# A change to a kernel

A Trainium2 kernel in raw Bass. Each change is traced through the code before it is run; then its result is given, and at the end why.

## The inputs

From the reference program:

~~~python
D_MODEL = 1024
BATCH = 1
SEQ = 512
DEPTH = 2
CHUNK = 64
Q_BLOCK = 128
D_MIX = D_MODEL
N_GROUPS = 4
GROUP_WIDTH = D_MIX // N_GROUPS
HEAD_DIM = 64
GROUP_HEADS = GROUP_WIDTH // HEAD_DIM
MLA_Q_LORA = D_MODEL // 4
MLA_KV_LORA = D_MODEL // 8
MLA_NOPE = HEAD_DIM
MLA_ROPE = HEAD_DIM // 2
MLA_V = HEAD_DIM
ROPE_BASE = 10000.0
DIFF_QK = HEAD_DIM // 2
IDX_HEADS = 8
IDX_DIM = 32
TOPK_MAX = 256
CONV_WIDTH = 3
NUM_BUCKETS = 32
MAX_DISTANCE = 128
N_BIAS_HEADS = 2 * GROUP_HEADS + GROUP_HEADS
NORM_EPS = 1e-6
NEG = -1e30
IN_COLS = sum(w for _, w in IN_SPLITS)
DEPTH_2 = 1
MIX_WIDTH = D_MODEL
N_HEADS = MIX_WIDTH // HEAD_DIM
N_HEADS_B = N_HEADS // 4
N_HEADS_A = N_HEADS - N_HEADS_B
WIDTH_A = N_HEADS_A * HEAD_DIM
WIDTH_B = N_HEADS_B * HEAD_DIM
DILATED_PATTERNS = ((128, 1), (512, 4), (2048, 16))
DIL_BLOCK = 128
MOBA_BLOCK = 256
MOBA_TOPK = 3
MOBA_QCHUNK = 64
N_MEM = 256
CROSS_HEADS = 4
CROSS_HEAD_DIM = D_MODEL // CROSS_HEADS
REL_BUCKETS = 32
def setup_inputs(seed=0):
    out = dict(first_inputs(seed))
    for name, value in second_inputs(seed + 1).items():
        if name != "x":
            out[name + "_2"] = value
    return out
def setup_inputs(seed=0):
    import zlib
    import numpy as np
    out = dict(_drawn_inputs(seed))
    spreads = {}
    factors = {'mla_qa_g': 8.0,
     'mla_kva_g': 7.48,
     'g_out_b_2': 3.321,
     'g_cross_2': 8.0,
     'g_mem_2': 8.0,
     'g_ffn2_2': 3.751}
    for name, (base, spread) in spreads.items():
        noise = np.random.default_rng([zlib.crc32(name.encode()), seed]).standard_normal(out[name].shape)
        drawn = base * np.exp(spread * noise) if base else spread * noise
        out[name] = __import__('jax').numpy.asarray(drawn.astype(out[name].dtype))
    for name, factor in factors.items():
        out[name] = (out[name] * factor).astype(out[name].dtype)
    return out
~~~

## The kernel

This version passes the check below. Parts that the changes do not touch are left out, as marked.

~~~python
from contextlib import ExitStack
import numpy as np
import concourse.bass as bass
from concourse import mybir
P = 128
S = 512
D = 1024
KC = D // P
NT = S // P
NQB = S // P
DEPTH = 2
CHUNK = 64
TOPK = S // 4
D_FF = 2816
FC = D_FF // P
# ... lines 16 to 37 left out
G_FFN1, G_MIX, G_OUT, G_CROSS, G_MEM, G_FFN2, G_FINAL, G_FIRST = range(0, 64, 8)
# ... lines 39 to 57 left out
FFN_JOBS = 2 * FC + KC
# ... lines 59 to 72 left out
FINAL_JOB = FFN2_JOB + FFN_JOBS
# ... lines 74 to 83 left out
R_NORM, R_LATENT, R_SUBLN, LAYER_ROOTS = 0, 1, 2, 3
R_FIRST, R_MIX, R_MEM, R_HEADS, R_CROSS, R_FFN2, R_FINAL = range(DEPTH * LAYER_ROOTS, DEPTH * LAYER_ROOTS + 7)
N_FIRST, N_MIX, N_CROSS, N_FFN2, N_FINAL = range(DEPTH, DEPTH + 5)
# ... lines 87 to 115 left out
def build(nc, x, wstream, params, gains, tab1, tab2, hot1, hot2, rope, ident_in, mem, lines1, lines2, out):
    ctx = ExitStack()
    with ctx:
# ... lines 119 to 123 left out
        def over(name, of, shape, word=0):
            return nc.alloc_sbuf_tensor_at(name, shape, F32, offset=place[of] + 4 * word)
        def sem(name):
            return ctx.enter_context(nc.semaphore(name))
        def bank(name):
            return ctx.enter_context(nc.psum_tensor(name, [P, S], F32))
        proj = [bank("proj0"), bank("proj1")]
        score = [bank("score0"), bank("score1")]
        turned = [bank("turned0"), bank("turned1")]
        opsum = [bank("o0"), bank("o1")]
# ... lines 134 to 136 left out
        xT = sb("xT", [P, KC, S])
        hhi = sb("hhi", [P, KC, S])
        hlo = sb("hlo", [P, KC, S])
        yT = sb("yT", [P, KC, S])
        ylo = over("ylo", "yT", [P, KC, S])
        R = sb("R", [P, S])
        ident = sb("ident", [P, P])
# ... lines 144 to 149 left out
        ms = sb("ms", [P, 16])
        prob = sb("prob", [P, 4, S])
# ... lines 152 to 156 left out
        pT = sb("pT", [P, 2, S])
        tanh = sb("tanh", [P, 2, S])
        tmp = sb("tmp", [P, 2, S])
# ... lines 160 to 171 left out
        bias1 = view(N_B1 + 1, S)
        qidxT, kidxT, widx = view(2, S), view(S), view(NT, 8)
        qA, kA, krope = view(4, S), view(4, S), view(2, S)
        ropes = view(2, S)
        cqn, ckvn = qidxT, kidxT
        bqT, bkT, cqT, ckT = view(2, S), view(2, S), view(2, S), view(2, S)
        vA, vBC = view(NT, 4 * HD), view(NT, 8 * HD)
        dBC = view(4, S)
        dB, dC = dBC[:, 0:2, :], dBC[:, 2:4, :]
        dU = tmp
        index = view(NQB - 1, S)
        relu = dBC
        cbias = view(4, S)
# ... lines 185 to 194 left out
        bias2 = view(N_B2 + 1, S)
        qT2, kT2, v2 = view(2, S), view(2, S), view(2, S)
# ... lines 197 to 200 left out
        o2sq = memnat[:, :, 0:S]
        ckT2, cv2, cqT2 = view(KC, MEM), view(2, D), view(KC, S)
        at[0] = at2
        onat = view(NT, D)
        assert ARENA - 2 * FC * S >= B2_EARLY * S
        inner_hi = over("inner_hi", "arena", [P, FC, S], ARENA - 2 * FC * S)
        inner_lo = over("inner_lo", "arena", [P, FC, S], ARENA - FC * S)
# ... lines 208 to 211 left out
        x_loaded, consts_loaded, par_loaded = sem("x_loaded"), sem("consts_loaded"), sem("par_loaded")
# ... lines 213 to 216 left out
        job_done = sem("job_done")
        job_free = [sem("job_free0"), sem("job_free1")]
        sq_ready, sq_added, sum_done = sem("sq_ready"), sem("sq_added"), sem("sum_done")
        mean_ready, root_ready = sem("mean_ready"), sem("root_ready")
# ... lines 221 to 238 left out
        turn_done, turn_out, pv_done = sem("turn_done"), sem("turn_out"), sem("pv_done")
        o_free = [sem("o_free0"), sem("o_free1")]
        oBsq_ready, y_done = sem("oBsq_ready"), sem("y_done")
        y_hi, y_ready = sem("y_hi"), sem("y_ready")
        ffn_step, inner_done, inner_split = sem("ffn_step"), sem("inner_done"), sem("inner_split")
        inner_ready = sem("inner_ready")
# ... lines 245 to 251 stand in the diff
        def sqg_of(c):
            return sqg[0 if c == 0 else 4 if c == KC - 1 else 1 + (c - 1) % 3]
        GATE_JOB = list(range(J_GAB, J_GAB + 4)) + list(range(J_GCD, J_GCD + 4))
        SPREAD_NO = {r: 2 * DEPTH + n for n, r in enumerate((R_FIRST, R_MIX, R_HEADS, R_CROSS, R_FFN2))}
        spread = [tmp[:, :, :].rearrange("p a b -> p (a b)").rearrange("p (a b) -> p a b", b=P),
# ... lines 257 to 263 left out
        def wait_out(eng, L, *jobs):
            for j in jobs:
                eng.wait_ge(job_free[bank_of(j)], uses(L, j) + 1)
        def wait_out2(eng, *jobs):
            for j in jobs:
                eng.wait_ge(job_free[j % 2], j // 2 + 1)
        def slot_used(eng, n):
            for at, j0, parts in ((FFN1_AT, FFN1_JOB, 0), (FFN2_AT, FFN2_JOB, 2 * KC)):
                if at <= n < at + 2 * FC:
                    eng.wait_ge(job_done, j0 + n - at + 1)
                    return
                m = n - at - 2 * FC
                if 0 <= m < 3 * KC:
                    if m % 3 < 2:
                        eng.wait_ge(part_done, parts + m // 3 * 2 + m % 3 + 1)
                    else:
                        eng.wait_ge(job_done, j0 + 2 * FC + m // 3 + 1)
                    return
            if n < KV_AT:
                what = (("Q", "K", "VT")[(n - PAIR_AT) % 3], (n - PAIR_AT) // 3)
            elif n < MIXOUT_AT:
                what = ("KV", n - KV_AT)
            else:
                what = (("OUT", "CQ", "CO")[(n - MIXOUT_AT) // KC], (n - MIXOUT_AT) % KC)
# ... lines 288 to 293 stand in the diff
            for n, (tab, hot, heads) in enumerate(((tab1, hot1, N_B1), (tab2, hot2, N_B2))):
                sp.dma_start(tabbuf[0:34, n, 0:heads], tab).then_inc(tab_loaded[n], 16)
                sp.dma_start(hotbuf[0:34, n, :], hot).then_inc(tab_loaded[n], 16)
            sp.wait_ge(x_loaded, 16 * NT)
            for s in range(RING):
                sp.dma_start(ring[:, s, :], wstream[s]).then_inc(wload[s], 16)
            for n, (heads, lines) in enumerate(((N_B1, lines1), (N_B2, lines2))):
                wait_out2(sp, BIAS_JOB + 2 * n, BIAS_JOB + 2 * n + 1)
                sp.dma_start(lines, linebuf[0:heads, n, :]).then_inc(line_saved, 16)
            sp.wait_ge(line_saved, 32)
            sp.wait_ge(job_done, PRE_JOBS)
            for h in range(N_B1):
                sp.dma_start(bias1[:, h, :], bass.AP(lines1.tensor, h * FW, [[1, P], [1, S]])).then_inc(bias1_loaded, 16)
            sp.dma_start(ropes[HD:HD + 32, :, :], rope).then_inc(bias1_loaded, 16)
            def load(n, s):
                src = wstream[n] if isinstance(n, int) else wstream[bass.ds(n, 1)].rearrange("a p n -> p (a n)")
                sp.dma_start(ring[:, s, :], src).then_inc(wload[s], 16)
            with sp.Fori(0, DEPTH) as L:
                for i in range(LAYER_SLOTS):
                    sp.wait_ge(job_done, layer_job(L, SLOT_JOB[i]) + 1)
                    load(L * LAYER_SLOTS + (i + RING), i % RING)
            def load2(first, last):
                for n in range(first, last):
                    if n + RING < N_SLOTS:
                        slot_used(sp, n)
                        load(n + RING, n % RING)
            def load_ffn(n0, j0):
                with sp.Fori(0, FC // 2) as i:
                    for s in range(4):
                        sp.wait_ge(job_done, i * 4 + (j0 + s + 1))
                        load(i * 4 + (n0 + s + RING), s)
                load2(n0 + 2 * FC, n0 + FFN_SLOTS)
            def load_bias2(heads):
                for h in heads:
                    sp.dma_start(bias2[:, h, :], bass.AP(lines2.tensor, h * FW, [[1, P], [1, S]])).then_inc(bias2_loaded, 16)
            load_bias2(range(B2_EARLY))
            load_ffn(FFN1_AT, FFN1_JOB)
            sp.wait_ge(job_done, FFN1_JOB + FFN_JOBS)
            load_bias2(range(B2_EARLY, N_B2))
# ... lines 333 to 338 stand in the diff
            pool.memset(halves[:, :], 0.0).then_inc(ones_set, 1)
            pool.memset(mhalf[:, :], -0.5).then_inc(ones_set, 1)
            pool.wait_ge(ones_set, 3)
            pool.memset(halves[0:HD, 0:1], 1.0).then_inc(ones_set, 1)
            pool.memset(halves[HD:P, 1:2], 1.0).then_inc(ones_set, 1)
            def root(n):
                pool.tensor_tensor(ms[:, 0:n], ms[:, 0:n], mhalf[:, 0:n], ALU.pow).then_inc(root_ready, 1)
# ... lines 346 to 367 left out
            def layer(L):
                pool.wait_ge(krope_moved, L + 1)
                pool.tensor_tensor(krope[HD:HD + 32, 0, :], krope[HD:HD + 32, 0, :], ropes[HD:HD + 32, 0, :], ALU.mult)\
                    .then_inc(krope_step, 1)
                pool.tensor_tensor(krope[HD:HD + 32, 1, :], krope[HD:HD + 32, 1, :], ropes[HD:HD + 32, 1, :], ALU.mult)\
# ... lines 373 to 393 left out
            with pool.Fori(0, DEPTH - 1) as L:
# ... lines 395 to 397 left out
            layer(DEPTH - 1)
# ... lines 399 to 430 left out
            add_squares(N_FINAL)
            norm_root(len(SPREAD_NO) + 2 * DEPTH)
        @block.tensor
        def _(pe):
            for n, heads in enumerate((N_B1, N_B2)):
                pe.wait_ge(tab_loaded[n], 32)
                for half in range(2):
                    j = BIAS_JOB + 2 * n + half
                    if j >= 2:
                        pe.wait_ge(job_free[j % 2], j // 2)
# ... lines 441 to 445 left out
            for c in range(KC):
                j = XT_JOB + c
                pe.wait_ge(job_free[j % 2], j // 2)
# ... lines 449 to 459 left out
            def norm_sum(n):
# ... lines 461 to 463 left out
                add_squares(turned[0], 0, sq_last).then_inc(sum_done, 1)
# ... lines 465 to 469 left out
            def norm_spread(r):
                pe.wait_ge(spread_ready, r + 1)
                spread_roots(turned[1], spread[0]).then_inc(spread_done, 1)
# ... lines 473 to 496 left out
            with pe.Fori(0, DEPTH) as L:
                def bank_free(j):
                    pe.wait_ge(job_free[bank_of(j)], uses(L, j))
# ... lines 500 to 556 left out
                spread_roots(turned[0], spread[0][:, NT:2 * NT, :]).then_inc(spread_done, 1)
# ... lines 558 to 583 left out
                def scores(a):
# ... lines 585 to 602 left out
                    pe.matmul(score[b][:, 0:W], lhsT, rhs, start=True, stop=True).then_inc(score_done, 1)
# ... lines 604 to 627 left out
                def fill(a):
                    if a in FILL:
                        in_job(FILL[a])
                    if a == SUB_SUM:
                        for pair in range(2):
# ... lines 633 to 635 left out
                            add_squares(proj[bank_of(j)], 0, oBsq[:, pair, :], True, weights=halves[:, :]).then_inc(job_done, 1)
# ... lines 637 to 652 left out
            def bank2(j):
                pe.wait_ge(job_free[j % 2], j // 2)
                return proj[j % 2]
# ... lines 656 to 659 left out
            def h_there(norm):
                def there(k):
                    if k == SUM_CHUNK:
                        norm_sum(norm)
                        if norm == N_FIRST:
# ... lines 665 to 667 left out
                            add_squares(turned[0], NT, sqg_of(KC - 1)).then_inc(sumg_done, 1)
                    pe.wait_ge(h_ready, H_OF[norm] * KC + k + 1)
                return there
            def ffn(j0, n0, norm, r):
                s0 = low_no(n0)
                def up_jobs(i, first=False):
                    for s in range(4):
                        j = j0 + s
                        pe.wait_ge(job_free[j % 2], i * 2 + j // 2)
                        pe.wait_ge(lo_ready, i * 4 + (s0 + s + 1))
                        products(proj[j % 2][:, :], s, s % 2, range(KC), hhi, hlo, chunk_of,
                                 there=h_there(norm) if first and s == 0 else None).then_inc(job_done, 1)
                        if first and s == 0:
                            norm_spread(r)
                            if r == R_FIRST:
                                spread_roots(turned[0], spread[0][:, NT:2 * NT, :]).then_inc(R1_ready, 1)
                up_jobs(0, True)
                with pe.Fori(1, FC // 2) as i:
                    up_jobs(i)
                j1, s1 = j0 + 2 * FC, s0 + 2 * FC
                with pe.Fori(0, 2) as i:
                    for c in range(4):
                        j = j1 + c
                        pe.wait_ge(job_free[j % 2], i * 2 + j // 2)
                        for u in range(3):
                            s = 3 * c + u
                            pe.wait_ge(lo_ready, i * 12 + (s1 + s + 1))
                            blocks = range(8 * u, min(8 * u + 8, FC))
                            if c == 0:
                                pe.wait_ge(inner_ready, (r != R_FIRST) * FC + blocks[-1] + 1)
                            products(proj[j % 2][:, :], s % RING, s % 2, blocks, inner_hi, inner_lo, chunk_of,
                                     first=(u == 0), last=(u == 2)).then_inc(job_done if u == 2 else part_done, 1)
# ... lines 700 to 726 left out
            def scores2(a):
# ... lines 728 to 732 left out
                pe.matmul(score[a % 2][:, 0:width(qb)], qT2[h * HD:(h + 1) * HD, pair % 2, qb * P:(qb + 1) * P],
                          kT2[h * HD:(h + 1) * HD, pair % 2, 0:width(qb)], start=True, stop=True).then_inc(score_done, 1)
            def turn2(g, kbs):
                pe.wait_ge(turn_out, GR2 + g - 1)
                pe.wait_ge(diag_ready, SM2 + g + 1)
                for kb in range(kbs):
                    mm = pe.matmul(turned[g % 2][:, kb * P:(kb + 1) * P], prob[:, g % 4, kb * P:(kb + 1) * P],
                                   diag[:, g % 4, :], start=True, stop=True)
                mm.then_inc(turn_done, 1)
            def pv2(g):
# ... lines 743 to 746 left out
                for kb in range(qb + 1):
                    at_v = kb * P + h * HD
                    mm = pe.matmul(opsum[pair % 2][h * HD:(h + 1) * HD, qb * P:(qb + 1) * P], v2[:, pair % 2, at_v:at_v + HD],
                                   pT[:, g % 2, kb * P:(kb + 1) * P], start=(kb == 0), stop=(kb == qb))
                mm.then_inc(pv_done, 1)
            def kv_job(n):
                j = MIX_JOB["KV", n]
                b = bank2(j)
# ... lines 755 to 778 left out
            add_squares(turned[0], 0, o2sq[:, 0, :], True)
            pe.wait_ge(o2sq_ready, KC - 1)
            add_squares(turned[0], NT, o2sq[:, 1, :])
            pe.wait_ge(o2sq_ready, KC)
            add_squares(turned[0], NT, sq[:, 0, :]).then_inc(o2sum_done, 1)
# ... lines 784 to 786 left out
            spread_roots(turned[1], spread[0][:, 0:NT, :])
            spread_roots(turned[0], spread[0][:, NT:2 * NT, :]).then_inc(spread_done, 1)
# ... lines 789 to 793 left out
            out_jobs("OUT", MIXOUT_AT, KC * DEPTH)
# ... lines 795 to 799 left out
            def scores3(a):
# ... lines 801 to 803 left out
                for i in range(2):
                    mm = pe.matmul(score[a % 2][:, 0:MEM], cqT2[:, 2 * h + i, qb * P:(qb + 1) * P], ckT2[:, 2 * h + i, :],
                                   start=(i == 0), stop=(i == 1))
                mm.then_inc(score_done, 1)
            def pv3(g):
                h, qb = g // 4, g % 4
                pe.wait_ge(turn_out, GR2 + 64 + g + 1)
                for i in range(2):
                    if qb == 0:
                        pe.wait_ge(o_free[i], (PR2 + 8) // 2 + h)
                    for kb in range(2):
                        mm = pe.matmul(opsum[i][:, qb * P:(qb + 1) * P], cv2[:, kb, (2 * h + i) * P:(2 * h + i + 1) * P],
                                       pT[:, g % 2, kb * P:(kb + 1) * P], start=(kb == 0), stop=(kb == 1))
                mm.then_inc(pv_done, 1)
            attend(range(16), [(a, [a]) for a in range(16)], scores3, lambda g: turn2(64 + g, 2), pv3, lambda a: None)
            out_jobs("CO", CO_AT, KC * (DEPTH + 1))
# ... lines 820 to 833 stand in the diff
                act.dma_start(xnat[:, t, :], x[t * P:(t + 1) * P, :]).then_inc(x_loaded, 16)
            act.dma_start(ident[:, :], ident_in).then_inc(consts_loaded, 16)
            act.dma_start(gain[:, :], gains).then_inc(consts_loaded, 16)
            act.dma_start(par[:, :], params[0]).then_inc(par_loaded, 16)
            for n, heads in enumerate((N_B1, N_B2)):
                for half in range(2):
                    j = BIAS_JOB + 2 * n + half
                    act.wait_ge(job_done, j + 1)
                    act.activation(linebuf[0:heads, n, half * (FW // 2):(half + 1) * (FW // 2)],
                                   proj[j % 2][0:heads, 0:FW // 2], ACT.Copy, scale=-1.0).then_inc(job_free[j % 2], 1)
            def square(n, c):
                if 3 <= c < KC - 1:
                    act.wait_ge(sq_added, n * (KC - 2) + max(1, c - 3))
                act.activation(sq[:, c % 3, :] if c < KC - 1 else sq_last, xT[:, c, :], ACT.Square).then_inc(sq_ready, 1)
            def high(src, dst, ready, scale=1.0):
                act.activation(rounded(dst), src, ACT.Copy, scale=scale).then_inc(ready, 1)
            def make_high(s, h, half=None):
                if half is None:
                    high(ring[:, s, :], whi[:, h, :], hi_ready)
                elif half == 0:
                    act.activation(rounded(whi[:, h, 0:SLOT // 2]), ring[:, s, 0:SLOT // 2], ACT.Copy)
                else:
                    high(ring[:, s, SLOT // 2:SLOT], whi[:, h, SLOT // 2:SLOT], hi_ready)
            def make_high2(n, half=None):
                if half != 1:
                    act.wait_ge(wload[n % RING], 16 * (n // RING + 1))
                    slot_used(act, n - 2)
                make_high(n % RING, n % 2, half)
            def high_h(gain_of, n, last_there, second):
                for c in range(KC):
# ... lines 864 to 868 left out
                    high(xT[:, c, :], hhi[:, c, :], hh_ready, gain_of(c))
            def copy_R(spreads):
                act.wait_ge(spread_done, spreads)
                act.activation(R[:, :], turned[1][:, :], ACT.Copy).then_inc(R_ready, 1)
            def softmax_exp(n, i, W):
                act.wait_ge(min_ready, n)
                act.activation(prob[:, i, 0:W], prob[:, i, 0:W], ACT.Exp, bias=negmax[:, i:i + 1], scale=-1.0,
                               accum_out=rowsum[:, i:i + 1]).then_inc(exp_ready, 1)
            def copy_turned(g, W, turns, pvs):
# ... lines 878 to 880 left out
                act.activation(pT[:, g, 0:W], turned[g][:, 0:W], ACT.Copy).then_inc(turn_out, 1)
# ... lines 882 to 886 left out
            with act.Fori(0, DEPTH) as L:
                def take(j):
                    act.wait_ge(job_done, layer_job(L, j) + 1)
                    return proj[bank_of(j)]
                def copy(j, dst, scale=1.0, cols=S):
                    src = take(j)
                    act.activation(dst, src[:, 0:cols], ACT.Copy, scale=scale).then_inc(job_free[bank_of(j)], 1)
                def prepare_after(j, half=None):
                    for i in PREP[j]:
                        if half != 1:
# ... lines 897 to 899 left out
                        make_high(i % RING, i % 2, half)
                act.wait_ge(par_loaded, L * 16 + 16)
# ... lines 902 to 911 left out
                act.activation(krope[HD:HD + 32, 1, :], krope[HD + 32:P, 1, :], ACT.Copy).then_inc(krope_moved, 1)
                prepare_after(J_KROPE)
                copy(J_WIDX, widx[:, :, :].rearrange("p t h -> p (t h)"), cols=8 * NT)
                for n in range(IDX_UNITS):
# ... lines 916 to 919 left out
                    act.activation(relu[:, n % 4, 0:width(qb)], score[n % 2][:, 0:width(qb)], ACT.Relu).then_inc(relu_ready, 1)
# ... lines 921 to 926 left out
                for j in range(J_VT[0], J_GAB):
                    if j in J_VT:
                        prepare_after(j)
                    else:
                        n = J_VN.index(j)
                        src = take(j)
                        act.activation(vBC[:, :, n * P:(n + 1) * P], src[:, :].rearrange("p (t c) -> p t c", c=P), ACT.Copy)\
                            .then_inc(job_free[bank_of(j)], 1)
                def gate(n):
# ... lines 936 to 938 left out
                    act.activation(tanh[:, n % 2, :], yT[:, n, :], ACT.Tanh, scale=0.5).then_inc(tanh_ready, 1)
# ... lines 940 to 945 left out
                for h in range(4):
                    src = take(J_UQ + h)
                    act.activation(qA[0:96, h, :], src[0:96, :], ACT.Copy, scale=-(96 ** -0.5))
                    act.activation(swq[HD:HD + 32, h, :], src[96:P, :], ACT.Copy, scale=-(96 ** -0.5)).then_inc(job_free[bank_of(J_UQ + h)], 1)
                for pair in range(2):
                    src = take(J_UK + pair)
                    act.activation(kA[0:HD, 2 * pair, :], src[0:HD, :], ACT.Copy)
                    act.activation(kA[0:HD, 2 * pair + 1, :], src[HD:P, :], ACT.Copy).then_inc(job_free[bank_of(J_UK + pair)], 1)
                for half in range(2):
                    src = take(J_UV + half)
                    act.activation(vA[:, 2 * half:2 * half + 2, :], src[:, :].rearrange("p (t c) -> p t c", c=256), ACT.Copy)\
                        .then_inc(job_free[bank_of(J_UV + half)], 1)
# ... lines 958 to 986 left out
                act.dma_start(par[:, :], params[bass.ds(L + 1, 1)].rearrange("a p n -> p (a n)")).then_inc(par_loaded, 16)
# ... lines 988 to 1009 left out
            def ffn(j0, n0, f, norm):
                def up_jobs(i):
                    for s in range(2):
                        j = j0 + 2 * s
                        prepare_up(i, 2 * s)
                        act.wait_ge(job_free[j % 2], i * 2 + (j // 2 + 1))
                        act.activation(tanh[:, s, :], tmp[:, s, :], ACT.Tanh, scale=0.5).then_inc(tanh_ready, 1)
                        prepare_up(i, 2 * s + 1)
                        act.wait_ge(inner_done, i * 2 + (f * FC + s + 1))
                        act.activation(rounded(inner_hi[:, bass.ds(i * 2 + s, 1), :].rearrange("p a n -> p (a n)")
                                               if not isinstance(i, int) else inner_hi[:, 2 * i + s, :]),
                                       tmp[:, s, :], ACT.Copy).then_inc(inner_split, 1)
                def prepare_up(i, s):
                    act.wait_ge(wload[(s + 2) % RING], i * 16 + 16 * ((n0 + s + 2) // RING + 1))
                    act.wait_ge(job_done, i * 4 + (j0 + s + 1))
                    make_high((s + 2) % RING, s % 2)
                up_jobs(0)
                with act.Fori(1, FC // 2) as i:
                    up_jobs(i)
                for t in range(3 * KC):
                    n = n0 + 2 * FC + t + 2
                    if n < min(n0 + FFN_SLOTS + 1, N_SLOTS):
                        make_high2(n)
                    if t % 3 == 2:
                        c = t // 3
                        if c < KC - 1:
                            wait_out2(act, j0 + 2 * FC + c)
                            square(norm, c)
            ffn(FFN1_JOB, FFN1_AT, 0, N_MIX)
# ... lines 1039 to 1041 left out
            def kv_copy(n):
                j = MIX_JOB["KV", n]
                act.wait_ge(job_done, j + 1)
                if n < KC:
                    dst, src = ckT2[:, n, :], proj[j % 2][:, 0:MEM]
                else:
                    dst = cv2[:, :, (n - KC) * P:(n - KC + 1) * P]
                    src = proj[j % 2][:, 0:MEM].rearrange("p (t c) -> p t c", c=P)
                act.activation(dst, src, ACT.Copy).then_inc(job_free[j % 2], 1)
            def after_mix(what, n, half=None):
                j = MIX_JOB[what, n]
                if what in ("Q", "K", "VT"):
                    if slot_after(what, n) < KV_AT:
                        make_high2(slot_after(what, n), half)
                    return
                if half == 1:
# ... lines 1058 to 1060 left out
                if what == "MT":
                    act.wait_ge(job_done, j + 1)
                    act.activation(memT[:, n, :], proj[j % 2][:, 0:MEM], ACT.Copy).then_inc(job_free[j % 2], 1)
                    wait_out2(act, j)
                    act.activation(memsq[:, n, :], memT[:, n, :], ACT.Square).then_inc(memsq_ready, 1)
                if what == "VN":
# ... lines 1067 to 1069 left out
                    act.activation(v2[:, n % 2, :], proj[j % 2][:, :], ACT.Copy).then_inc(job_free[j % 2], 1)
            for what in MIX_ORDER[:4 + KC]:
                after_mix(*what)
            def square_heads(c, to):
                act.wait_ge(o_free[c % 2], (PR2 + c) // 2 + 1)
                act.activation(to, yT[:, c, :], ACT.Square).then_inc(o2sq_ready, 1)
            for a in range(64 + LOOK + 2):
# ... lines 1077 to 1081 left out
                for half in range(2):
                    if a - 1 - half in MIX_FILL:
                        after_mix(*MIX_FILL[a - 1 - half], half)
# ... lines 1085 to 1090 left out
            def high_y2(c):
                high(yT[:, c, :], hhi[:, c, :], y_hi)
# ... lines 1093 to 1124 left out
                        high_y2(2 * h + i)
            out_jobs("CO", CO_AT, N_FFN2)
            high_h(lambda c: gain[:, G_FFN2 + c:G_FFN2 + c + 1], N_FFN2, lambda: wait_out2(act, MIX_JOB["CO", KC - 1]),
                   lambda: make_high2(FFN2_AT + 1))
            copy_R(SPREAD_NO[R_FFN2] + 1)
            ffn(FFN2_JOB, FFN2_AT, 1, N_FINAL)
# ... lines 1131 to 1146 stand in the diff
                dve.wait_ge(hi_ready, count)
                dve.tensor_tensor(rounded(wlo[:, s, :]), ring[:, s, :], whi[:, h, :], ALU.subtract).then_inc(lo_ready, 1)
            def make_low2(n):
                make_low(n % RING, n % 2, split_no(n) + 1)
            def low_h(h8, c, gain_ap):
                dve.wait_ge(hh_ready, h8 + (c + 1))
                dve.scalar_tensor_tensor(rounded(hlo[:, c, :]), xT[:, c, :], gain_ap, hhi[:, c, :], ALU.mult, ALU.subtract)\
                    .then_inc(h_ready, 1)
            def low_y(count, c):
                dve.wait_ge(y_hi, count)
                dve.tensor_tensor(rounded(ylo[:, c, :]), yT[:, c, :], hhi[:, c, :], ALU.subtract).then_inc(y_ready, 1)
            def mean_squares(src, parts):
                for to, src_at, n, size in parts:
                    ins = dve.tensor_scalar(ms[:, to:to + n], src[:, src_at:src_at + n], 1.0 / size, EPS, ALU.mult, ALU.add)
                return ins
            def spread_diag(r, to, columns):
                dve.wait_ge(root_ready, r + 1)
                for i, c in enumerate(columns):
                    ins = dve.tensor_scalar(to[:, i, :], ident[:, :], ms[:, c:c + 1], None, ALU.mult)
                return ins
            def norm(n, h8, r, gain_of, second):
                for c in range(SUM_CHUNK + 1):
                    low_h(h8, c, gain_of(c))
                dve.wait_ge(sum_done, n + 1)
                mean_squares(turned[0], ((0, 0, NT, D),)).then_inc(mean_ready, 1)
                for c in range(SUM_CHUNK + 1, KC):
                    low_h(h8, c, gain_of(c))
# ... lines 1174 to 1185 left out
            def row_diag(n, i, extra=None):
                dve.wait_ge(rrow_ready, n)
                if extra is None:
                    dve.tensor_scalar(diag[:, i, :], ident[:, :], rrow[:, i:i + 1], None, ALU.mult).then_inc(diag_ready, 1)
                else:
                    dve.tensor_scalar(diag[:, i, :], ident[:, :], rrow[:, i:i + 1], extra, ALU.mult, ALU.mult)\
                        .then_inc(diag_ready, 1)
            def residual(j_done, j, c, scale):
                dve.wait_ge(job_done, j_done)
                dve.scalar_tensor_tensor(xT[:, c, :], proj[j % 2][:, :], scale, xT[:, c, :], ALU.mult, ALU.add)\
                    .then_inc(job_free[j % 2], 1)
            def scaled(dst, src, factors, scale=1.0):
                if scale == 1.0:
                    return dve.tensor_tensor(dst, src, factors, ALU.mult)
                return dve.scalar_tensor_tensor(dst, src, scale, factors, ALU.mult, ALU.mult)
            for c in range(KC):
                j = XT_JOB + c
                dve.wait_ge(job_done, j + 1)
                dve.tensor_copy(xT[:, c, :], proj[j % 2][:, :]).then_inc(job_free[j % 2], 1)
            dve.wait_ge(consts_loaded, 16 * 2)
            dve.tensor_tensor(gain2[:, :], gain[:, G_FIRST:G_FIRST + KC], gain[:, G_FFN1:G_FFN1 + KC], ALU.mult)\
                .then_inc(gain2_ready, 1)
            make_low(0, 0, 1)
            with dve.Fori(0, DEPTH) as L:
# ... lines 1210 to 1214 left out
                def take(j):
                    dve.wait_ge(job_done, layer_job(L, j) + 1)
                    return proj[bank_of(j)]
                def out_of(j, dst, scale=1.0):
                    scaled(dst, take(j)[:, :], R[:, :], scale).then_inc(job_free[bank_of(j)], 1)
                dve.wait_ge(par_loaded, L * 16 + 16)
                norm(L, L * KC, L * LAYER_ROOTS + R_NORM, lambda c: par[:, P_NORM + c:P_NORM + c + 1],
                     lambda: make_low(1, 1, L * LAYER_SPLIT + 2))
                for i in range(2):
                    a = P_LAM + 64 * i
                    dve.tensor_tensor_reduce(lamtmp[:, 32 * i:32 * i + 32],
                                             par[:, a:a + 32], par[:, a + 32:a + 64], 1.0, 0.0,
                                             ALU.mult, ALU.add, lam[:, i:i + 1]).then_inc(lam_step, 1)
# ... lines 1228 to 1234 left out
                scaled(krope[HD + 32:P, 1, :], src[HD + 32:P, :], R[HD + 32:P, :]).then_inc(job_free[bank_of(J_KROPE)], 1)
                prepare_after(J_KROPE)
                wait_out(dve, L, J_WIDX)
                for n in range(IDX_UNITS):
# ... lines 1239 to 1242 left out
                    if h == 0:
                        dve.tensor_scalar(index[:, qb - 1, 0:W], relu[:, n % 4, 0:W], w, None, ALU.mult).then_inc(idx_added, 1)
                    else:
                        dve.wait_ge(idx_added, L * IDX_UNITS + (n - 2))
                        dve.scalar_tensor_tensor(index[:, qb - 1, 0:W], relu[:, n % 4, 0:W], w, index[:, qb - 1, 0:W],
                                                 ALU.mult, ALU.add).then_inc(idx_added, 1)
# ... lines 1249 to 1278 left out
                mean_squares(turned[0], ((0, 0, NT, 256), (NT, NT, NT, 128))).then_inc(mean_ready, 1)
# ... lines 1280 to 1302 left out
                for qb in range(1, NQB):
                    dve.wait_ge(topk_step, L * steps + (steps - 3 + qb))
                    dve.tensor_scalar(index[:, qb - 1, 0:width(qb)], index[:, qb - 1, 0:width(qb)], TAKEN / 2, NEG,
                                      ALU.is_gt, ALU.mult).then_inc(mask_ready, 1)
                dve.wait_ge(lam_exp, L + 1)
                dve.tensor_tensor(lam[:, 4:5], lam[:, 3:4], lam[:, 2:3], ALU.subtract).then_inc(lam_ready, 1)
                dve.tensor_tensor(lam[:, 6:7], par[:, P_SUBLN:P_SUBLN + 1], par[:, P_LCOMP:P_LCOMP + 1], ALU.mult).then_inc(lam_ready, 1)
# ... lines 1310 to 1313 left out
                for h in range(4):
                    wait_out(dve, L, J_UQ + h)
                    dve.tensor_tensor(qA[r, h, :], qA[r, h, :], ropes[r, 0, :], ALU.mult).then_inc(rope_step, 1)
                    dve.tensor_tensor(swq[r, h, :], swq[r, h, :], ropes[r, 1, :], ALU.mult).then_inc(rope_step, 1)
# ... lines 1318 to 1330 left out
                def o_out(pair6):
                    branch, pair = pair6 // 2, pair6 % 2
                    dve.wait_ge(pv_done, L * LAYER_GR + 8 * (pair6 + 1))
                    if branch == 1:
                        dve.tensor_copy(oB[:, pair, :], opsum[pair6 % 2][:, :]).then_inc(o_free[pair6 % 2], 1)
                    else:
                        c = 2 * branch + pair
                        dve.wait_ge(gate_ready, L * 8 + (c + 1))
                        dve.tensor_tensor(yT[:, c, :], opsum[pair6 % 2][:, :], yT[:, c, :], ALU.mult)\
                            .then_inc(o_free[pair6 % 2], 1)
                def conv(j, part):
# ... lines 1342 to 1344 left out
                    if part == 0:
                        out_of(j, dU[:, i, :])
                        wait_out(dve, L, j)
                        dve.tensor_tensor(dU[:, i, :], dU[:, i, :], dC[:, i, :], ALU.mult).then_inc(conv_step, 1)
                    if part == 1:
                        dve.wait_ge(conv_step, s0 + 1)
                        dve.tensor_scalar(dC[:, i, :], dU[:, i, :], w[2], None, ALU.mult).then_inc(conv_step, 1)
                    if part in (1, 2):
                        late = part
                        dve.wait_ge(conv_step, s0 + (1 + late))
                        dve.scalar_tensor_tensor(dC[:, i, late:S], dU[:, i, 0:S - late], w[2 - late], dC[:, i, late:S],
                                                 ALU.mult, ALU.add).then_inc(conv_step, 1)
                    if part == 3:
                        dve.wait_ge(conv_step, s0 + 4)
                        dve.tensor_tensor(dC[:, i, :], dC[:, i, :], dB[:, i, :], ALU.mult).then_inc(conv_step, 1)
                        dve.wait_ge(gate_ready, L * 8 + (6 + i + 1))
                        dve.wait_ge(conv_step, s0 + 5)
                        dve.tensor_tensor(yT[:, 6 + i, :], dC[:, i, :], yT[:, 6 + i, :], ALU.mult).then_inc(y_done, 1)
# ... lines 1363 to 1366 left out
                for a in range(LAST_STEP):
# ... lines 1368 to 1373 left out
                    if a < LAYER_SM:
                        row_min(a % 4, width(UNITS[a][2]), score[a % 2], bias_of(a))
# ... lines 1376 to 1389 left out
                    if a == SUB_MEAN:
                        for pair in range(2):
                            ins = mean_squares(take(J_SUBLN + pair), ((8 * pair, 0, 2 * NT, HD),))
                            ins.then_inc(job_free[bank_of(J_SUBLN + pair)], 1)
# ... lines 1394 to 1398 left out
                    if a == SUB_OUT:
                        for pair in range(2):
                            j = J_SUBLN + 2 + pair
                            dve.scalar_tensor_tensor(oB[:, pair, :], oB[:, pair, :], lam[:, 6:7], take(j)[:, :],
                                                     ALU.mult, ALU.mult).then_inc(job_free[bank_of(j)], 1)
                            wait_out(dve, L, j)
                            dve.wait_ge(gate_ready, L * 8 + (2 + pair + 1))
                            dve.tensor_tensor(yT[:, 2 + pair, :], oB[:, pair, :], yT[:, 2 + pair, :], ALU.mult).then_inc(y_done, 1)
                    for n, c in enumerate(Y_ORDER):
                        if Y_STEP[c] + 1 == a:
                            low_y(L * KC + (n + 1), c)
                for c in range(KC):
                    residual(layer_job(L, J_OUT + c) + 1, PRE_JOBS + J_OUT + c, c, 0.5)
                    if c < KC - 1:
# ... lines 1413 to 1419 stand in the diff
                        j = j0 + 2 * s
                        c = i * 2 + s
                        dve.wait_ge(job_done, i * 4 + (j + 1))
                        scaled(tmp[:, s, :], proj[j % 2][:, :], R[:, :]).then_inc(job_free[j % 2], 1)
                        if not (first and s == 0):
                            low_inner(c - 1, 1 - s)
                        make_low((2 * s + 2) % RING, 0, i * 4 + (s0 + 2 * s + 3))
                        if first and f == 0:
                            norm_first(4 * s)
                            norm_first(4 * s + 1)
                        dve.wait_ge(tanh_ready, c + (DEPTH * 8 + f * FC + 1))
                        dve.scalar_tensor_tensor(tmp[:, s, :], tanh[:, s, :], 1.0, tmp[:, s, :], ALU.add, ALU.mult)\
                            .then_inc(ffn_step, 1)
                        dve.wait_ge(job_done, i * 4 + (j + 2))
                        dve.wait_ge(ffn_step, c + (f * FC + 1))
                        dve.tensor_tensor(tmp[:, s, :], tmp[:, s, :], proj[(j + 1) % 2][:, :], ALU.mult)\
                            .then_inc(job_free[(j + 1) % 2], 1)
                        dve.wait_ge(job_free[(j + 1) % 2], i * 2 + ((j + 1) // 2 + 1))
                        dve.tensor_tensor(tmp[:, s, :], tmp[:, s, :], R[:, :], ALU.mult).then_inc(inner_done, 1)
                        make_low((2 * s + 3) % RING, 1, i * 4 + (s0 + 2 * s + 4))
                        if first and f == 0:
                            norm_first(4 * s + 2)
                            norm_first(4 * s + 3)
                def low_inner(c, s):
                    dve.wait_ge(inner_split, c + (f * FC + 1))
                    at = (lambda t: t[:, c, :]) if isinstance(c, int) else \
                        (lambda t: t[:, bass.ds(c, 1), :].rearrange("p a n -> p (a n)"))
                    dve.tensor_tensor(rounded(at(inner_lo)), tmp[:, s, :], at(inner_hi), ALU.subtract).then_inc(inner_ready, 1)
                up_jobs(0, True)
                with dve.Fori(1, FC // 2) as i:
                    up_jobs(i)
                low_inner(FC - 1, 1)
                for t in range(3 * KC):
                    n = n0 + 2 * FC + t + 2
                    if n < min(n0 + FFN_SLOTS + 1, N_SLOTS):
                        make_low2(n)
# ... lines 1456 to 1461 stand in the diff
            mean_squares(turned[0], ((0, 0, NT, D),))
            dve.tensor_scalar(ms[:, NT:2 * NT], turned[0][:, NT:2 * NT], 1.0 / D, None, ALU.mult).then_inc(meang_step, 1)
            dve.wait_ge(meang_step, 1)
            dve.scalar_tensor_tensor(ms[:, NT:2 * NT], ms[:, 0:NT], EPS, ms[:, NT:2 * NT], ALU.mult, ALU.add)\
                .then_inc(mean_ready, 1)
            for c in range(SUM_CHUNK + 1, KC):
# ... lines 1468 to 1470 left out
            dve.wait_ge(R_ready, DEPTH + 1)
            def norm_first(c):
                dve.wait_ge(R1_ready, 1)
                dve.scalar_tensor_tensor(xT[:, c, :], xT[:, c, :], gain_of(G_FIRST)(c), turned[0][:, :], ALU.mult, ALU.mult)
            ffn(FFN1_JOB, FFN1_AT, 0, N_MIX)
            norm(N_MIX, H_OF[N_MIX] * KC, R_MIX, gain_of(G_MIX), lambda: make_low2(PAIR_AT + 1))
            dve.wait_ge(R_ready, DEPTH + 2)
            def after_mix(what, n):
                j = MIX_JOB[what, n]
                if what in ("Q", "K", "VT"):
                    dve.wait_ge(job_done, j + 1)
                    scaled({"Q": qT2, "K": kT2, "VT": vT2}[what][:, n % 2, :], proj[j % 2][:, :], R[:, :],
                           -(HD ** -0.5) if what == "Q" else 1.0).then_inc(job_free[j % 2], 1)
# ... lines 1484 to 1486 left out
                if what == "MSUM":
                    dve.wait_ge(job_done, j + 1)
                    mean_squares(proj[j % 2], ((0, 0, MEM // P, D),)).then_inc(job_free[j % 2], 1)
                if what == "MROOT":
                    dve.wait_ge(job_done, j + 1)
                    for c in range(KC):
                        dve.scalar_tensor_tensor(memN[:, c, :], memT[:, c, :], gain_of(G_MEM)(c), proj[j % 2][:, 0:MEM],
                                                 ALU.mult, ALU.mult)\
                            .then_inc(*((memN_ready, 1) if c < KC - 1 else (job_free[j % 2], 1)))
            def o_out2(pair):
                dve.wait_ge(pv_done, GR2 + 8 * (pair + 1))
                dve.tensor_copy(yT[:, pair, :], opsum[pair % 2][:, :]).then_inc(o_free[pair % 2], 1)
# ... lines 1499 to 1502 left out
            for a in range(64 + LOOK + 3):
                if a < 64:
                    pair, qb, h = unit2(a)
                    scores_there(SM2 + a + 1, GR2 + a - 3 if a >= 4 else None)
                    row_min(a % 4, width(qb), score[a % 2], rising(bias2[:, 2 * pair + h, :], width(qb)))
# ... lines 1508 to 1518 left out
            mean_squares(turned[0], ((0, 0, NT, 768), (NT, NT, NT, 256))).then_inc(mean_ready, 1)
            spread_diag(R_HEADS, spread[0], range(2 * NT)).then_inc(spread_ready, 1)
            dve.wait_ge(spread_done, SPREAD_NO[R_HEADS] + 1)
            for c in range(KC):
                dve.scalar_tensor_tensor(yT[:, c, :], yT[:, c, :], gain_of(G_OUT)(c), turned[1 - c // 6][:, :],
                                         ALU.mult, ALU.mult).then_inc(heads_ready, 1)
                if c >= 2:
                    low_y(KC * DEPTH + c - 1, c - 2)
                if c == 4:
                    make_low2(MIXOUT_AT)
            for c in range(KC - 2, KC):
                low_y(KC * DEPTH + c + 1, c)
# ... lines 1531 to 1537 left out
            norm(N_CROSS, H_OF[N_CROSS] * KC, R_CROSS, gain_of(G_CROSS), lambda: make_low2(CQ_AT + 1))
            dve.wait_ge(R_ready, DEPTH + 3)
            for c in range(KC):
                j = MIX_JOB["CQ", c]
                dve.wait_ge(job_done, j + 1)
                scaled(cqT2[:, c, :], proj[j % 2][:, :], R[:, :], -1.0 / 16).then_inc(job_free[j % 2], 1)
                make_low2(CQ_AT + c + 2)
            def o_out3(h):
                dve.wait_ge(pv_done, GR2 + 64 + 4 * (h + 1))
                for i in range(2):
                    dve.tensor_copy(yT[:, 2 * h + i, :], opsum[i][:, :]).then_inc(o_free[i], 1)
            for a in range(16 + LOOK + 4):
                if a < 16:
                    scores_there(SM2 + 64 + a + 1, GR2 + 64 + a - 3)
                    row_min(a % 4, MEM, score[a % 2], bias2[:, N_B2, 0:MEM])
# ... lines 1553 to 1556 left out
                if a >= LOOK + 5 and (a - LOOK - 5) % 4 == 0:
                    o_out3((a - LOOK - 5) // 4)
                if a >= LOOK + 6 and (a - LOOK - 6) % 4 == 0:
                    for c in range((a - LOOK - 6) // 2, (a - LOOK - 6) // 2 + 2):
                        low_y(KC * (DEPTH + 1) + c + 1, c)
            out_jobs("CO", CO_AT)
# ... lines 1563 to 1573 stand in the diff
def _pad(w, words):
    return np.concatenate([w, np.zeros(w.shape[:-1] + (words - w.shape[-1],), np.float32)], axis=-1)
def _ffn_slots(gu, down):
    both = _blocks(gu).reshape(2, FC, P, SLOT).transpose(1, 0, 2, 3).reshape(2 * FC, P, SLOT)
    d = _pad(_blocks(down), 3 * SLOT).reshape(KC, P, 3, SLOT).transpose(0, 2, 1, 3).reshape(3 * KC, P, SLOT)
    return [both, d]
# ... lines 1580 to 1617 left out
def kernel(**inputs):
# ... lines 1619 to 1622 left out
    for l in range(DEPTH):
# ... lines 1624 to 1634 left out
    params = np.zeros((DEPTH + 1, P, N_PAR), np.float32)
    for l in range(DEPTH):
# ... lines 1637 to 1657 left out
    ang = (np.arange(S, dtype=np.float32)[None, :] * freq[:, None]).astype(np.float32)
# ... lines 1659 to 1666 left out
    aps.append(nc.dram_tensor("out", (S, D), F32, kind="ExternalOutput").ap())
# ... lines 1668 to 1670 left out
~~~

## The check

Each version is built for the chip and then run in the instruction-level simulator with its race detector on. The run must end, and the outputs must be finite and agree with the reference within bounds. A version can fail by a data race, a semaphore race, a deadlock, NaN or inf, wrong values, a read of memory that it has not written, or a refusal by the build. The simulator fills memory that was never written with NaN and refuses most reads of bytes that still belong to an earlier tile.

## Change 1, to the kernel above

~~~diff
--- before.py
+++ after.py
@@ -245,7 +245,8 @@
         o2sq_ready, o2sq_added, o2sum_done = sem("o2sq_ready"), sem("o2sq_added"), sem("o2sum_done")
         heads_ready = sem("heads_ready")
         memsq_ready, memN_ready = sem("memsq_ready"), sem("memN_ready")
-        xg_ready, out_saved = sem("xg_ready"), sem("out_saved")
+        xg_ready, final_turned, out_saved = sem("xg_ready"), sem("final_turned"), sem("out_saved")
+        onat_ready = [sem("onat_ready0"), sem("onat_ready1")]
         UNITS, GROUPS = layer_units(), layer_groups()
         ENDS = {g[0]: n for n, g in enumerate(GROUPS)}
         cbias_users = [a for a, u in enumerate(UNITS) if u[0] == "C" and u[2]]
@@ -288,6 +289,8 @@
             eng.wait_ge(job_done, MIX_JOB[what] + 1)
         def slot_after(what, n):
             return PAIR_AT + 3 * n + ("Q", "K", "VT").index(what) + 2
+        final_bank = [proj[FINAL_JOB % 2], proj[1 - FINAL_JOB % 2], score[0], score[1], opsum[0], opsum[1], turned[1],
+                      proj[FINAL_JOB % 2]]
         block = ctx.enter_context(nc.Block())
         @block.sync
         def _(sp):
@@ -333,6 +336,12 @@
             sp.dma_start(memnat, mem.rearrange("(t p) d -> p t d", p=P)).then_inc(mem_loaded, 16)
             load2(PAIR_AT, FFN2_AT)
             load_ffn(FFN2_AT, FFN2_JOB)
+            for n in range(8):
+                t, half = n // 2, n % 2
+                sp.wait_ge(onat_ready[half], t + 1)
+                sp.dma_start(out[t * P:(t + 1) * P, half * S:(half + 1) * S], onat[:, t, half * S:(half + 1) * S])\
+                    .then_inc(out_saved, 16)
+            sp.wait_ge(out_saved, 16 * 8)
         @block.gpsimd
         def _(pool):
             pool.memset(ones[:, :], 1.0).then_inc(ones_set, 1)
@@ -820,14 +829,17 @@
             ffn(FFN2_JOB, FFN2_AT, N_FFN2, R_FFN2)
             for n in range(8):
                 t, half = n // 2, n % 2
-                if n == 2:
+                if n < 2:
+                    bank2(FINAL_JOB + n)
+                if n == 1:
                     norm_sum(N_FINAL)
-                b = bank2(FINAL_JOB + n)
+                if n == 7:
+                    pe.wait_ge(onat_ready[0], 1)
                 for c in range(4):
                     if t == 0:
                         pe.wait_ge(xg_ready, 4 * half + c + 1)
-                    mm = pe.transpose(b[:, c * P:(c + 1) * P], yT[:, 4 * half + c, t * P:(t + 1) * P], ident[:, :])
-                mm.then_inc(job_done, 1)
+                    mm = pe.transpose(final_bank[n][:, c * P:(c + 1) * P], yT[:, 4 * half + c, t * P:(t + 1) * P], ident[:, :])
+                mm.then_inc(final_turned, 1)
         @block.scalar
         def _(act):
             for t in range(NT):
@@ -1131,16 +1143,9 @@
             wait_out2(act, FINAL_JOB - 1)
             square(N_FINAL, KC - 1)
             act.wait_ge(root_ready, R_FINAL + 1)
-            for n in range(8):
-                j = FINAL_JOB + n
-                t, half = n // 2, n % 2
-                act.wait_ge(job_done, j + 1)
-                act.activation(onat[:, t, half * S:(half + 1) * S], proj[j % 2][:, :], ACT.Copy, scale=ms[:, t:t + 1])\
-                    .then_inc(job_free[j % 2], 1)
-                if half:
-                    wait_out2(act, j - 1, j)
-                    act.dma_start(out[t * P:(t + 1) * P, :], onat[:, t, :]).then_inc(out_saved, 16)
-            act.wait_ge(out_saved, 16 * NT)
+            for t in range(NT):
+                act.wait_ge(final_turned, 2 * t + 1)
+                act.activation(onat[:, t, 0:S], final_bank[2 * t][:, :], ACT.Copy, scale=ms[:, t:t + 1]).then_inc(onat_ready[0], 1)
         @block.vector
         def _(dve):
             def make_low(s, h, count):
@@ -1413,7 +1418,7 @@
                         prepare_after(J_OUT + c)
             def gain_of(g0):
                 return lambda c: gain[:, g0 + c:g0 + c + 1]
-            def ffn(j0, n0, f, norm8):
+            def ffn(j0, n0, f, next_norm):
                 s0 = split_no(n0)
                 def up_jobs(i, first=False):
                     for s in range(2):
@@ -1456,6 +1461,9 @@
                     if t % 3 == 2:
                         c = t // 3
                         residual(j0 + 2 * FC + c + 1, j0 + 2 * FC + c, c, 0.25)
+                        if next_norm == N_FINAL:
+                            wait_out2(dve, j0 + 2 * FC + c)
+                            dve.tensor_scalar(yT[:, c, :], xT[:, c, :], gain_of(G_FINAL)(c), None, ALU.mult).then_inc(xg_ready, 1)
             for c in range(SUM_CHUNK + 1):
                 low_h(H_OF[N_FIRST] * KC, c, gain2[:, c:c + 1])
             dve.wait_ge(sumg_done, 1)
@@ -1563,11 +1571,13 @@
             norm(N_FFN2, H_OF[N_FFN2] * KC, R_FFN2, gain_of(G_FFN2), lambda: make_low2(FFN2_AT + 1))
             dve.wait_ge(R_ready, DEPTH + 4)
             ffn(FFN2_JOB, FFN2_AT, 1, N_FINAL)
-            for c in range(KC):
-                wait_out2(dve, FINAL_JOB - KC + c)
-                dve.tensor_scalar(yT[:, c, :], xT[:, c, :], gain_of(G_FINAL)(c), None, ALU.mult).then_inc(xg_ready, 1)
             dve.wait_ge(sum_done, N_FINAL + 1)
             mean_squares(turned[0], ((0, 0, NT, D),)).then_inc(mean_ready, 1)
+            dve.wait_ge(root_ready, R_FINAL + 1)
+            for t in range(NT):
+                dve.wait_ge(final_turned, 2 * t + 2)
+                dve.tensor_scalar(onat[:, t, S:2 * S], final_bank[2 * t + 1][:, :], ms[:, t:t + 1], None, ALU.mult)\
+                    .then_inc(onat_ready[1], 1)
 def _blocks(w):
     k, n = w.shape
     return w.reshape(k // P, P, n // P, P).transpose(2, 1, 0, 3).reshape(n // P, P, -1)
~~~

### Trace

1. The hunks, in order.
 - Semaphores `final_turned` and `onat_ready0/1` are added.
 - `final_bank` lists eight PSUM targets: both `proj`, both `score`, both `opsum`, `turned[1]`, then `proj[FINAL_JOB % 2]` again.
 - The sync queue gains eight output DMAs, each one `[128, 512]` half of `onat`, and a final wait.
 - PE final loop: `bank2` only for n < 2, `norm_sum(N_FINAL)` at n = 1, a wait on `onat_ready[0]` at n = 7, transposes into `final_bank[n]`, increment of `final_turned`.
 - ACT final loop: only even n, left half of `onat`; its DMAs go.
 - DVE `ffn`: last parameter renamed `next_norm`; for `N_FINAL` it writes `yT[:, c, :]` right after each residual.
 - DVE tail: the `yT` loop goes; odd n are scaled into the right half of `onat`.

2. Bank plan, with b = FINAL_JOB % 2. Even n: proj[b], score[0], opsum[0], turned[1], read by ACT. Odd n: proj[1-b], score[1], opsum[1], proj[b], read by DVE. The only bank used twice is proj[b], at n = 0 and n = 7. `norm_sum` writes turned[0], which is not in the list. So ACT and DVE never read the same bank at a time unless n = 0 and n = 7 overlap.

3. Is proj[b] rewritten under ACT's read? PE runs `if n == 7: pe.wait_ge(onat_ready[0], 1)`, and that increment is attached to ACT's t = 0 activation, which reads final_bank[0]. The transpose of n = 7 starts after that read, and DVE's read waits on `final_turned` 8. Closed by that wait.

4. Counts of `final_turned`. PE increments on the last transpose of each n, and the Trainium skill's tensor-engine page states that matmuls start and complete in program order. After n the value is n + 1. ACT at t = 0 waits 1 (n = 0), t = 1 waits 3 (n = 2), t = 3 waits 7 (n = 6). DVE at t = 0 waits 2 (n = 1), t = 3 waits 8 (n = 7). Only PE increments it, so no other increment can meet a wait.

5. Could PE write score, opsum or turned[1] before older readers finish? PE no longer waits by job for n = 2 to 6. `score` was last read by DVE `row_min` and `opsum` by DVE `o_out3`, both earlier on DVE than its CO and FFN2 work. PE passed `job_free` waits met by DVE's FFN2 instructions, and `bank2(FINAL_JOB + 1)` covers late residuals. The opsum copies also feed `low_y`, behind `y_ready`, on which the CO operands depend. `turned[1]` was last read by ACT in `copy_R(SPREAD_NO[R_FFN2] + 1)`, which increments `R_ready`; DVE waits `R_ready` at `DEPTH + 4` before its FFN2 products, whose `job_free` PE then waits on. All four orders exist through those semaphores.

6. First two banks. `bank2(FINAL_JOB + n)` for n = 0 and 1 waits `job_free[j % 2] >= j // 2`, so every earlier job on either proj bank was evacuated. No job numbered FINAL_JOB or later increments `job_done` or `job_free` now. Remaining waits: DVE and ACT wait at most on FINAL_JOB - 1, and sync's `slot_used` and `load_ffn` name jobs within FFN2. Nothing printed waits for the removed increments.

7. Does writing `yT` inside the FFN2 down phase overwrite live data? `ylo` lies on `yT` and was PE's low operand for the CO products. DVE's residuals for CO waited on `job_done` of those jobs, and they precede FFN2 on DVE. FFN2 down uses `inner_hi` and `inner_lo`, in the arena. ACT's `high_y2` reads were followed by `y_hi` waits in `low_y`. No later printed reader remains.

8. Same-engine read after write of xT: residual c writes `xT[:, c, :]`, then the scaling reads it. The vector page of the Trainium skill warns that the engine's drain does not make this safe without a semaphore. Here `wait_out2(dve, j0 + 2 * FC + c)` waits `job_free[j % 2] >= j // 2 + 1`, which the residual's own increment meets last on that bank, all earlier jobs having been freed. The first trip c = 0, a middle trip c = 3 and c = 7 (job FINAL_JOB - 1) behave alike. ACT's `square` only reads xT.
 The branch compares with `N_FINAL`, passed only in the second `ffn` call; `gain_of` is defined above `ffn`.

9. PE operands: for t = 0 it waits `xg_ready` 1..4 (n = 0) and 5..8 (n = 1); DVE makes exactly 8 increments in order of c. For t >= 1 all eight chunks are there.

10. Is there a cycle? PE at n = 1 waits in `norm_sum` for the squares, which need ACT's `square(N_FINAL, 7)` after the last residual; neither needs a final transpose. The lines of `norm_sum` are left out, but the call now comes earlier in PE order than before. Then DVE waits `sum_done`, gives `mean_ready`, the pool takes the root, and ACT and DVE pass `root_ready >= R_FINAL + 1`. ACT t = 0 needs `final_turned` 1, already given, so n = 7 is released. Sync follows onat_ready. No cycle.

11. `ms` on DVE: mean values are replaced in place by the pool, and the new `dve.wait_ge(root_ready, R_FINAL + 1)` comes after them and before the scalar reads. Operands are a PSUM fp32 input with an SBUF `[128, 1]` scalar and an SBUF output; one PSUM tensor is legal on this engine, and all start in partition 0.

12. `onat` bytes. It is a view in the arena and may lie over bias2, attention or inner buffers; its exact start depends on omitted lines. DVE is a new writer, but its waits on `final_turned` and `root_ready` place it after all FFN2 matmuls, which read the inner buffers, and after earlier phases. ACT and DVE write disjoint columns 0:512 and 512:1024.

13. Output: sync waits `onat_ready[half] >= t + 1`, where ACT alone increments index 0 and DVE alone index 1, in order. Eight DMAs cover distinct blocks of `out`; only their full total of 128 is awaited, so sharing `out_saved` gives no ambiguous partial count. The values are unchanged: ms times the transposed gain-scaled x.

14. Transposes into the new banks are fp32 in 128-column pieces of one bank, as wide as [128, 512] fp32 allows: 2 KiB. Old score or PV data are fully overwritten: four pieces times 128 columns, all partitions; the transpose form is that already used for proj.

15. No fault was met. The riskiest new access is the transpose into proj[b] at n = 7, closed by `pe.wait_ge(onat_ready[0], 1)`; next is turned[1], closed through `R_ready` and DVE's job_free. The forecast is a pass, with slight doubt left for the omitted lines.

Verdict before the run: it passes the check (chance of passing: 92 in 100).

### Result

The version failed with a semaphore race.

~~~text
SemaphoreRace: The program ends on core 0 but no engine of the core is ordered after these semaphore increments. Wait for each on core 0 before the program ends (a plain Pool drain also waits for Pool's own DMAs):
  semaphore $110 par_loaded: Activation (I-8374) (incremented it to 48)
~~~

## Trying a fix

The message names `par_loaded`, raised to 48 by an Activation DMA, with nothing ordered after it. ACT loads `params[0]` (16) before the layers, then `params[L + 1]` in each of the DEPTH = 2 trips (32, 48). The printed layer waits are `L * 16 + 16`, so 32 at most; the last increment has no wait of its own. It was likely covered because the old output DMAs used ACT's queue after it, and `act.wait_ge(out_saved, 16 * NT)` saw their completion. Change 1 removed that wait and issues the output from SP, whose completion orders nothing on ACT's rings. A repair can wait for 48 somewhere. The end of ACT's program does so without delaying its last activations and keeps the output on SP. ACT's `x_loaded` load has a printed full-count wait on SP; `consts_loaded` has one on DVE.

~~~diff
--- before.py
+++ after.py
@@ -1147,4 +1147,5 @@
                 act.wait_ge(final_turned, 2 * t + 1)
                 act.activation(onat[:, t, 0:S], final_bank[2 * t][:, :], ACT.Copy, scale=ms[:, t:t + 1]).then_inc(onat_ready[0], 1)
+            act.wait_ge(par_loaded, 16 * (DEPTH + 1))
         @block.vector
         def _(dve):
~~~

The new wait asks for 16 * 3 = 48, exactly the initial load plus two layer loads, so ACT ends after the named increment. All three DMAs are issued earlier by ACT itself and need nothing that follows the wait, so no deadlock arises. No data or bank order changes. The message lists only this semaphore, so the remaining doubt is a value fault behind the end-of-program report, or an omitted load on `par_loaded`. Chance of passing: 93 in 100.

The patched version passed the check.

The run confirms that the wait for 48 closes the reported increment and that no second fault was hidden behind it; the patched version was not run on a chip. The patch cures the fault. It stands after ACT's last activation and takes back no part of the change. The same wait at the end of another engine's program would also do, for instance beside sync's final `out_saved` wait.

## Why change 1 failed

The rule that decides comes from the message: some engine must be ordered after every DMA's semaphore increment before the program ends. Before the change, ACT's later output DMAs on its own queue and their wait likely gave that order; the message does not say so, and neither run tests it.

Harm on a chip is unclear (not run). No printed line waits for the last parameter row, which was issued long before the end. The Trainium skill's DMA page says that a DMA's semaphore increment lands only after every earlier write from the same DMA engine. In ACT's queue the parameter load stands before the old output DMAs; SP's output DMAs are in another queue, and each DMA engine takes turns between queues. So no printed line of the failing version guarantees that the load's increments land before the program ends.

The trace in hindsight. Step 6 stopped short. What it says holds, but it asked only which remaining waits lose an increment, not which increments lose their wait; it followed only `job_done` and `job_free`, and closed with "Nothing printed waits for the removed increments." The removed `act.wait_ge(out_saved, 16 * NT)` was never asked what else it ordered. Step 13 checked the new wait for 128 on sync against the eight output DMAs only; that count is right, but the step did not ask whether another DMA was still open at the end.

No step visited `par_loaded`. Listing each DMA semaphore's final value beside its largest printed wait would have shown 48 against 32, and so that this load depended on some other wait for its order. Step 15's "No fault was met" falls with it. Steps 2, 4 and 10, on banks, counts and cycles, agree with the printed lines, and the patched version keeps that design unchanged.

To carry over. When a change removes an engine's last completion wait or moves it to another queue, compare the final value of every DMA semaphore on the old queue with the largest wait left on it. A smaller wait is not yet a fault, but then some other wait (or, for Pool's own DMAs, a plain Pool drain) must be ordered after the last increment. A trailing prefetch that no one uses still needs an ordered end.
